# A change to a kernel

A Trainium2 kernel in Tile for eight cores. Each change is traced through the code before it is run; then its result is given, and at the end why.

## The inputs

From the reference program:

~~~python
D_MODEL = 1024
BATCH = 1
SEQ = 512
DEPTH = 2
EXPAND = 2
BRANCH = EXPAND * D_MODEL
N_HEADS = 16
QK_HALF = 64
V_DIM = 2 * QK_HALF
QK_WIDTH = N_HEADS * 2 * QK_HALF
N_MIXERS = 2
CHUNK = 128
SGU_GROUPS = 16
SGU_GROUP_DIM = BRANCH // SGU_GROUPS
N_BUCKETS = 32
MAX_DISTANCE = 128
Q_BLOCK = 128
EPS = 1e-6
N_ATTN = (DEPTH + 1) // 2
N_SGU = DEPTH // 2
kernel_name = "hybrid_diffattn_chunked_sgu"
_drawn_inputs = setup_float32
def setup_float32(seed: int = 0) -> dict:
    key = jax.random.key(0)
    ks = jax.random.split(key, 17)
    f32 = jnp.float32
    n = lambda k, shape, s: jax.random.normal(k, shape, f32) * s
    return {
        "x": n(ks[0], (BATCH, SEQ, D_MODEL), 1.0),
        "rel_bias": n(ks[1], (N_BUCKETS, N_HEADS), 0.5),
        "attn_norm": 1.0 + n(ks[2], (N_ATTN, D_MODEL), 0.02),
        "attn_w_in": n(ks[3], (N_ATTN, D_MODEL, 2 * QK_WIDTH + 2 * BRANCH), D_MODEL ** -0.5),
        "attn_lam_q1": n(ks[4], (N_ATTN, QK_HALF), 0.1),
        "attn_lam_k1": n(ks[5], (N_ATTN, QK_HALF), 0.1),
        "attn_lam_q2": n(ks[6], (N_ATTN, QK_HALF), 0.1),
        "attn_lam_k2": n(ks[7], (N_ATTN, QK_HALF), 0.1),
        "attn_subln": 1.0 + n(ks[8], (N_ATTN, V_DIM), 0.02),
        "attn_w_out": n(ks[9], (N_ATTN, BRANCH, D_MODEL), BRANCH ** -0.5),
        "sgu_norm": 1.0 + n(ks[10], (N_SGU, D_MODEL), 0.02),
        "sgu_w_in": n(ks[11], (N_SGU, D_MODEL, 3 * BRANCH), D_MODEL ** -0.5),
        "sgu_v_norm": 1.0 + n(ks[12], (N_SGU, BRANCH), 0.02),
        "sgu_w_s": n(ks[13], (N_SGU, SGU_GROUPS, CHUNK, CHUNK), CHUNK ** -0.5),
        "sgu_b_s": 1.0 + n(ks[14], (N_SGU, SGU_GROUPS, CHUNK), 0.02),
        "sgu_w_out": n(ks[15], (N_SGU, BRANCH, D_MODEL), BRANCH ** -0.5),
        "final_norm": 1.0 + n(ks[16], (D_MODEL,), 0.02),
    }
def setup_float32(seed=0):
    import zlib
    import numpy as np
    out = dict(_drawn_inputs(seed))
    spreads = {}
    factors = {'attn_lam_k1': 3.421,
     'attn_lam_q2': 3.625,
     'attn_subln': 5.257,
     'sgu_norm': 3.438,
     'sgu_v_norm': 8.0,
     'sgu_b_s': 6.214,
     'final_norm': 2.856}
    for name, (base, spread) in spreads.items():
        noise = np.random.default_rng([zlib.crc32(name.encode()), seed]).standard_normal(out[name].shape)
        drawn = base * np.exp(spread * noise) if base else spread * noise
        out[name] = __import__('jax').numpy.asarray(drawn.astype(out[name].dtype))
    for name, factor in factors.items():
        out[name] = (out[name] * factor).astype(out[name].dtype)
    return out
def setup_inputs():
    return {k: jnp.asarray(v).astype(jnp.bfloat16) for k, v in setup_float32(0).items()}
~~~

## The kernel

This version passes the check below. Lines that stand in the diff are not repeated here, as marked.

~~~python
import math
import numpy as np
import concourse.bass as bass
from concourse import mybir
AF = mybir.ActivationFunctionType
OP = mybir.AluOpType
AX = mybir.AxisListType
BF = mybir.dt.bfloat16
F32 = mybir.dt.float32
CORE = ("core_a", "core_b", "hbm")
ALL = [list(range(8))]
EPS = 1e-6
def input_shard_spec():
    return {
        "rel_bias": (None, CORE),
        "sgu_v_norm": (None, CORE),
        "sgu_w_s": (None, CORE, None, None),
        "sgu_b_s": (None, CORE, None),
    }
def _bucket(n):
    if n < 16:
        return n
    big = 16 + int(np.float32(np.log(np.float32(n) / np.float32(16))) / np.float32(math.log(8.0)) * np.float32(16))
    return min(big, 31)
def kernel(tc, ins, outs):
    nc = tc.nc
    V, S, G, T, SP = nc.vector, nc.scalar, nc.gpsimd, nc.tensor, nc.sync
    import ml_dtypes
    cst = np.zeros((128, 512), np.float32)
    cst[:, 0:128] = np.eye(128)
    cst[:, 128:256] = np.eye(128)[::-1]
    cst[:, 256:384] = np.triu(np.ones((128, 128)))
    cst[:, 384:512] = 1.0
    oh = np.zeros((33, 640), np.float32)
    for j in range(640):
        n = 511 - j
        if n >= 0:
            oh[_bucket(n), j] = 1.0
        else:
            oh[32, j] = 1.0
    cst_d = nc.inline_tensor(cst.astype(ml_dtypes.bfloat16), name="cst_tab")
    oh_d = nc.inline_tensor(oh.astype(ml_dtypes.bfloat16), name="oh_tab")
    rb_d = nc.dram_tensor("rb_scratch", [2, 640], BF)
    with tc.sbuf_pool(name="sb", bufs=1) as sb, tc.sbuf_pool(name="wk", bufs=3) as wk, \
         tc.psum_pool(name="psA", bufs=3) as psA, tc.psum_pool(name="psB", bufs=2) as psB, \
         tc.psum_pool(name="psC", bufs=2) as psC, tc.psum_pool(name="psD", bufs=1) as psD:
        def t(name, shape, dt=BF):
            return sb.tile(shape, dt, name=name)
        yA = [t(f"yA{h}", [128, 8, 64]) for h in range(2)]
        hA = [t(f"hA{i}", [128, 4, 8, 64]) for i in range(2)]
        vss = t("vss", [128, 8, 4], F32)
        zA = [t(f"zA{h}", [128, 8, 64]) for h in range(2)]
        fin_all = t("fin_all", [64, 8, 1024])
        shared = [*yA, *hA, vss, *zA, fin_all]
        with tc.collective(replica_groups=ALL, shared_outs=[s[:] for s in shared], sems=8) as cc:
            sem = iter(cc.sems)
            def a2a(dst, src):
                s = next(sem)
                inc = cc.remote_dma_broadcast_einops(dst[:], src, remote_sem=s, rearrange="R p (S f) -> S p R f")
                cc.wait_inc(s, inc, acquire=[dst[:]])
            def ag(dst, src, pat="R p f -> S p R f"):
# ... lines 62 to 151 stand in the diff
            V.tensor_reduce(ls[:], lp[:], AX.X, OP.add)
            le = t("le", [1, 2], F32)
            S.activation(le[:], ls[:], AF.Exp)
            nl1 = t("nl1", [1, 1], F32)
            lam_init = 0.8 - 0.6 * math.exp(0.0)
            V.tensor_tensor(nl1[:], le[:, 1:2], le[:, 0:1], OP.subtract)
# ... lines 158 to 180 stand in the diff
                    for k in range(8):
                        T.matmul(pj[:, (s - 2) * 256:(s - 1) * 256], hT[:, k, b * 128:(b + 1) * 128], w[:, s, k, :],
                                 start=(k == 0), stop=(k == 7))
                V.tensor_copy(vs[:, b, :], pj[:, 0:256])
                th = wk.tile([128, 256], F32, name="th")
                S.activation(th[:], pj[:, 256:512], AF.Tanh, scale=0.5)
                V.scalar_tensor_tensor(sg[:, b, :], th[:], 1.0, pj[:, 256:512], OP.add, OP.mult)
            nm = t("nm", [128, 2, 4, 2], F32)
            ll = t("ll", [128, 2, 4, 2], F32)
# ... lines 190 to 195 stand in the diff
                Ps[h, i] = P
                for f in range(2):
                    sp = psA.tile([128, 512], F32, name="sp", tag="A")
                    lo, hi = 64 * f, 64 * f + 64
                    T.matmul(sp[:, 0:n], Jm, Gb[:, h, 512 - n:512], start=True, stop=False)
# ... lines 201 to 214 stand in the diff
                    T.matmul(pt[:, j * 128:(j + 1) * 128], P[:, 1, j * 128:(j + 1) * 128], dg[:], start=False, stop=True)
                aT = wk.tile([128, 512], BF, name="aT")
                if i % 2 == 0:
# ... lines 218 to 308 stand in the diff
                T.transpose(wtp[:, g * 128:(g + 1) * 128], wsr[:, g, :], ident)
                V.tensor_tensor(wT[:, g, :], wtp[:, g * 128:(g + 1) * 128], triT, OP.mult)
            bB = t("bB", [128, 256])
            bp = psB.tile([128, 256], F32, name="bp", tag="B")
            T.matmul(bp[:], ones[0:1, :], bsr[:], start=True, stop=True)
            V.tensor_scalar(bB[:], bp[:], 0.5, None, OP.mult)
            gv = t("gv", [128, 2], F32)
# ... lines 316 to 324 stand in the diff
                        T.matmul(acc[:, o * 64:(o + 1) * 64], wt[:, r, h, o * 128:(o + 1) * 128], act[:, r, :],
                                 start=(r == 0), stop=(r == 7))
            xTf = xT[:].rearrange("p k f -> p (k f)")
            acc0 = psA.tile([128, 512], F32, name="acc0", tag="A")
            outproj(acc0, wo, yA[0], 0)
            x1p = wk.tile([128, 512], F32, name="x1p", tag="th2")
            V.tensor_tensor(x1p[:], acc0[:], xTf, OP.add)
# ... lines 332 to 350 stand in the diff
                                r1f[:].unsqueeze(1).broadcast_to([128, 4, 64]), OP.mult)
# ... lines 352 to 375 stand in the diff
                gp = psB.tile([128, 512], F32, name="gp", tag="B")
                for k in range(8):
                    T.matmul(gp[:], w2[:, 2, k, g * 128:(g + 1) * 128], hsl(k, 0, 8), start=(k == 0), stop=(k == 7))
                th = wk.tile([128, 512], F32, name="th2")
                S.activation(th[:], gp[:], AF.Tanh, scale=0.5)
                m = wk.tile([128, 512], BF, name="mm")
                V.scalar_tensor_tensor(m[:], th[:], 1.0, gp[:], OP.add, OP.mult)
                up = psB.tile([128, 512], F32, name="up", tag="B")
                for k in range(8):
                    T.matmul(up[:], w2[:, 0, k, g * 128:(g + 1) * 128], hsl(k, 0, 8), start=(k == 0), stop=(k == 7))
                V.tensor_tensor(m2[g][:], up[:], m[:], OP.mult)
# ... lines 387 to 393 stand in the diff
                                           bB[:, g * 128:(g + 1) * 128], OP.mult, OP.add)
                return yb
            def zout(g, yb):
                V.tensor_tensor(zT[g][:], yb[:].rearrange("p b f -> p (b f)"), m2[g][:], OP.mult)
                a2a(zA[g], zT[g][:])
            gate_u(0)
            y0 = mix(0)
            zout(0, y0)
            y1 = mix(1)
            gate_u(1)
            zout(1, y1)
            acc2 = psA.tile([128, 512], F32, name="acc2", tag="A")
            outproj(acc2, wp, zA[0], 0)
            x2p = wk.tile([128, 512], F32, name="x2p", tag="th2")
            V.tensor_tensor(x2p[:], acc2[:], x1[:], OP.add)
            acc3 = psA.tile([128, 512], F32, name="acc3", tag="A")
            outproj(acc3, wp, zA[1], 1)
            x2 = wk.tile([128, 512], F32, name="x2", tag="th2")
            V.tensor_tensor(x2[:], acc3[:], x2p[:], OP.add)
            sq2 = wk.tile([128, 512], BF, name="sq2", tag="mm")
            S.activation(sq2[:], x2[:], AF.Square)
# ... lines 415 to 431 stand in the diff
~~~

## The check

Each version is built for the chip and then run in the instruction-level simulator with its race detector on. The run must end, and the outputs must be finite and agree with the reference within bounds. A version can fail by a data race, a semaphore race, a deadlock, NaN or inf, wrong values, a read of memory that it has not written, or a refusal by the build. The simulator fills memory that was never written with NaN and refuses most reads of bytes that still belong to an earlier tile. Tile gives a tile its slot at its first write; tiles of one tag take their slots in the order in which the code first writes them, while other ready work may be reordered; a deadlock over slots is found when the kernel is built.

## Change 1, to the kernel above

~~~diff
--- before.py
+++ after.py
@@ -62,90 +62,103 @@
                 s = next(sem)
                 inc = cc.remote_dma_broadcast_einops(dst[:], src, remote_sem=s, repeat=pat)
                 cc.wait_inc(s, inc, acquire=[dst[:]])
+            pid = SP.partition_id()
+            ms_ = tc.manual_schedule(engines={mybir.EngineType.PE})
+            ms_.__enter__()
             jkt = t("jkt", [128, 1024])
-            pid = SP.partition_id()
             xs = t("xs", [128, 4, 1024])
             for i in range(4):
                 S.dma_start(out=xs[:, i, :], in_=ins["x"][0, i * 128:(i + 1) * 128, :])
-            C = t("C", [128, 512])
-            SP.dma_start(out=C[:], in_=cst_d[:])
-            ident, Jm, triT, ones = C[:, 0:128], C[:, 128:256], C[:, 256:384], C[:, 384:512]
-            grow = t("grow", [27, 128])
-            SP.dma_start(out=grow[0:8, :], in_=ins["attn_norm"][0].rearrange("(k p) -> k p", p=128))
-            wi = ins["attn_w_in"][0].rearrange("(k p) (s c) -> p k s c", p=128, c=256)
-            w = t("w", [128, 4, 8, 256])
-            for s in range(2):
-                SP.dma_start(out=w[:, s, :, :], in_=wi[:, :, bass.ds(pid + 8 * s, 1), :])
-            SP.dma_start(out=grow[8:16, :], in_=ins["sgu_norm"][0].rearrange("(k p) -> k p", p=128))
-            SP.dma_start(out=grow[16:24, :], in_=ins["final_norm"].rearrange("(k p) -> k p", p=128))
-            SP.dma_start(out=grow[24:25, :], in_=ins["attn_subln"][:, :])
-            SP.dma_start(out=grow[25:27, :], in_=ins["sgu_v_norm"][0].rearrange("(k p) -> k p", p=128))
+            C = t("C", [128, 384])
+            SP.dma_start(out=C[:], in_=cst_d[:, 0:384])
+            ident, Jm, triT = C[:, 0:128], C[:, 128:256], C[:, 256:384]
             ohs = t("ohs", [33, 640])
             SP.dma_start(out=ohs[:], in_=oh_d[:])
             tab = t("tab", [33, 2])
             V.memset(tab[32:33, :], -1e30)
             SP.dma_start(out=tab[0:32, :], in_=ins["rel_bias"][:, :])
+            grow = t("grow", [27, 128])
+            G.dma_start(out=grow[0:8, :], in_=ins["attn_norm"][0].rearrange("(k p) -> k p", p=128))
+            wi = ins["attn_w_in"][0].rearrange("(k p) (s c) -> p k s c", p=128, c=256)
+            w = t("w", [128, 4, 8, 256])
+            def load_w(s, a, b):
+                return SP.dma_start(out=w[:, s, a:b, :], in_=wi[:, a:b, bass.ds(pid + 8 * s, 1), :])
+            load_w(0, 0, 4)
+            load_w(0, 4, 8)
+            load_w(1, 0, 8)
+            ones = t("ones", [128, 128])
+            G.memset(ones[:], 1.0)
+            rsb = t("rsb", [2, 640])
+            for a, b in ((0, 512), (512, 640)):
+                rp = psB.tile([128, 512], F32, name="rp", tag="B")
+                T.matmul(rp[0:2, 0:b - a], tab[:, :], ohs[:, a:b], start=True, stop=True)
+                V.tensor_copy(rsb[:, a:b], rp[0:2, 0:b - a])
+            load_w(2, 0, 8)
+            load_w(3, 0, 8)
+            SP.dma_start(out=rb_d[:, :], in_=rsb[:])
+            Gb = t("Gb", [128, 2, 512])
+            SP.dma_start(out=Gb[:], in_=bass.AP(rb_d, 0, [[1, 128], [640, 2], [1, 512]]))
             lv = t("lv", [1, 4, 64])
-            for i, nm in enumerate(["attn_lam_q1", "attn_lam_q2", "attn_lam_k1", "attn_lam_k2"]):
-                SP.dma_start(out=lv[:, i, :], in_=ins[nm][:, :])
+            for i, nm_ in enumerate(["attn_lam_q1", "attn_lam_q2", "attn_lam_k1", "attn_lam_k2"]):
+                G.dma_start(out=lv[:, i, :], in_=ins[nm_][:, :])
+            G.dma_start(out=grow[8:16, :], in_=ins["sgu_norm"][0].rearrange("(k p) -> k p", p=128))
+            G.dma_start(out=grow[16:24, :], in_=ins["final_norm"].rearrange("(k p) -> k p", p=128))
+            G.dma_start(out=grow[24:25, :], in_=ins["attn_subln"][:, :])
+            G.dma_start(out=grow[25:27, :], in_=ins["sgu_v_norm"][0].rearrange("(k p) -> k p", p=128))
             xm = t("xm", [64, 1024])
-            for s in range(2, 4):
-                SP.dma_start(out=w[:, s, :, :], in_=wi[:, :, bass.ds(pid + 8 * s, 1), :])
             SP.dma_start(out=xm[:], in_=ins["x"][0].rearrange("(r p) d -> p r d", p=64)[:, bass.ds(pid, 1), :])
-            wsr = t("wsr", [128, 2, 128])
-            SP.dma_start(out=wsr[:], in_=ins["sgu_w_s"][0].rearrange("g t s -> t g s"))
-            bsr = t("bsr", [1, 256])
-            SP.dma_start(out=bsr[:], in_=ins["sgu_b_s"][:, :, :].rearrange("o g t -> o (g t)"))
             wo = t("wo", [128, 8, 2, 1024])
             wod = ins["attn_w_out"][0].rearrange("(r h p) d -> p r h d", p=128, h=2)
             for h in range(2):
                 for q in range(2):
                     SP.dma_start(out=wo[:, q * 4:q * 4 + 4, h, :], in_=wod[:, q * 4:q * 4 + 4, h, :])
+            wsr = t("wsr", [128, 2, 128])
+            SP.dma_start(out=wsr[:], in_=ins["sgu_w_s"][0].rearrange("g t s -> t g s"))
+            bsr = t("bsr", [1, 256])
+            SP.dma_start(out=bsr[:], in_=ins["sgu_b_s"][:, :, :].rearrange("o g t -> o (g t)"))
             si = ins["sgu_w_in"][0].rearrange("(k p) (s c) -> p k s c", p=128, c=256)
             w2 = t("w2", [128, 3, 8, 256])
             for s in (1, 2, 0):
                 SP.dma_start(out=w2[:, s, :, :], in_=si[:, :, bass.ds(pid + 8 * s, 1), :])
             wp = t("wp", [128, 8, 2, 1024])
             wpd = ins["sgu_w_out"][0].rearrange("(r h p) d -> p r h d", p=128, h=2)
-            for h in range(2):
-                for q in range(4):
-                    SP.dma_start(out=wp[:, q * 2:q * 2 + 2, h, :], in_=wpd[:, q * 2:q * 2 + 2, h, :])
-            mhalf = t("mhalf", [128, 64], F32)
-            G.memset(mhalf[:], -0.5)
-            def rsq(out, in_):
-                n = in_.shape[-1]
-                G.tensor_tensor(out, in_, mhalf[0:in_.shape[0], 0:n], OP.pow)
-            ss = t("ss", [128, 4], F32)
-            rs = t("rs", [128, 4], F32)
-            xn = t("xn", [128, 4, 1024])
-            hT = t("hT", [128, 8, 512])
-            for i in range(4):
-                jk = jkt
-                S.activation(jk[:, :], xs[:, i, :], AF.Square, accum_out=ss[:, i:i + 1])
-                ms = wk.tile([128, 1], F32, name="ms")
-                V.tensor_scalar(ms[:], ss[:, i:i + 1], 1.0 / 1024, EPS, OP.mult, OP.add)
-                rsq(rs[:, i:i + 1], ms[:])
-                V.tensor_scalar(xn[:, i, :], xs[:, i, :], rs[:, i:i + 1], None, OP.mult)
-            gps = psB.tile([128, 27], BF, name="gps", tag="B")
+            I32 = mybir.dt.int32
+            def newton(out, x, shape, tag):
+                y = wk.tile(shape, F32, name="nwy", tag=tag + "y")
+                a = wk.tile(shape, F32, name="nwa", tag=tag + "a")
+                V.tensor_scalar(y[:].bitcast(I32), x.bitcast(I32), -0.5, float(0x5f3759df), OP.mult, OP.add)
+                for it in range(2):
+                    V.scalar_tensor_tensor(a[:], y[:], -0.5, y[:], OP.mult, OP.mult)
+                    V.tensor_tensor(a[:], a[:], x, OP.mult)
+                    V.scalar_tensor_tensor(out if it == 1 else y[:], a[:], 1.5, y[:], OP.add, OP.mult)
+            def warm(n, cols=128):
+                for _ in range(n):
+                    wt_ = psA.tile([128, 512], F32, name="warm", tag="A")
+                    T.matmul(wt_[:, 0:cols], warmt[:, 0:128], warmt[:, 0:cols], start=True, stop=True)
+            warmt = t("warmt", [128, 512])
+            V.memset(warmt[:], 0.0)
+            warm(24)
+            gps = psB.tile([128, 8], BF, name="gps", tag="B")
             T.transpose(gps[:, 0:8], grow[0:8, :], ident[0:8, 0:8])
             gc = t("gc", [128, 27], F32)
             V.tensor_copy(gc[:, 0:8], gps[:, 0:8])
-            for k in range(8):
-                tp = psB.tile([128, 512], BF, name="tp", tag="B")
-                for i in range(4):
-                    T.transpose(tp[:, i * 128:(i + 1) * 128], xn[:, i, k * 128:(k + 1) * 128], ident)
-                if k % 2 == 0:
-                    V.tensor_scalar(hT[:, k, :], tp[:], gc[:, k:k + 1], None, OP.mult)
-                else:
-                    S.activation(hT[:, k, :], tp[:], AF.Copy, scale=gc[:, k:k + 1])
-            rsb = t("rsb", [2, 640])
-            for a, b in ((0, 512), (512, 640)):
-                rp = psB.tile([128, 512], F32, name="rp", tag="B")
-                T.matmul(rp[0:2, 0:b - a], tab[:, :], ohs[:, a:b], start=True, stop=True)
-                V.tensor_copy(rsb[:, a:b], rp[0:2, 0:b - a])
-            SP.dma_start(out=rb_d[:, :], in_=rsb[:])
-            Gb = t("Gb", [128, 2, 512])
-            SP.dma_start(out=Gb[:], in_=bass.AP(rb_d, 0, [[1, 128], [640, 2], [1, 512]]))
+            ss = t("ss", [128, 4], F32)
+            rs = t("rs", [128, 4], F32)
+            hT = t("hT", [128, 8, 512])
+            for i in range(4):
+                S.activation(jkt[:, :], xs[:, i, :], AF.Square, accum_out=ss[:, i:i + 1])
+                ms = wk.tile([128, 1], F32, name="ms")
+                V.tensor_scalar(ms[:], ss[:, i:i + 1], 1.0 / 1024, EPS, OP.mult, OP.add)
+                newton(rs[:, i:i + 1], ms[:], [128, 1], "n1")
+                xn = wk.tile([128, 1024], BF, name="xn", bufs=2)
+                V.tensor_scalar(xn[:], xs[:, i, :], rs[:, i:i + 1], None, OP.mult)
+                tp = psC.tile([128, 8, 128], BF, name="tp", tag="C")
+                for k in range(8):
+                    T.transpose(tp[:, k, :], xn[:, k * 128:(k + 1) * 128], ident)
+                V.tensor_tensor(hT[:, 0:6, i * 128:(i + 1) * 128], tp[:, 0:6, :],
+                                gc[:, 0:6].unsqueeze(2).broadcast_to([128, 6, 128]), OP.mult)
+                for k in (6, 7):
+                    S.activation(hT[:, k, i * 128:(i + 1) * 128], tp[:, k, :], AF.Copy, scale=gc[:, k:k + 1])
             lp = t("lp", [1, 2, 64], F32)
             V.tensor_tensor(lp[:], lv[:, 0:2, :], lv[:, 2:4, :], OP.mult)
             ls = t("ls", [1, 2], F32)
@@ -158,23 +171,20 @@
             V.tensor_scalar(nl1[:], nl1[:], -lam_init, None, OP.add)
             onef = t("onef", [1, 128], F32)
             V.memset(onef[:], 1.0)
-            nlp = psB.tile([128, 1], F32, name="nlp", tag="B")
-            T.matmul(nlp[:], onef[:], nl1[:], start=True, stop=True)
             nlam = t("nlam", [128, 1], F32)
-            V.tensor_copy(nlam[:], nlp[:])
             qT = [t(f"qT{h}", [128, 512]) for h in range(2)]
             kT = [t(f"kT{h}", [128, 512]) for h in range(2)]
             vs = t("vs", [128, 4, 256])
             sg = t("sg", [128, 4, 256])
-            def proj_qk(h):
-                for s, dst in ((0, qT[h]), (1, kT[h])):
-                    pj = psB.tile([128, 512], F32, name="pj", tag="B")
-                    for k in range(8):
-                        T.matmul(pj[:], w[:, s, k, h * 128:(h + 1) * 128], hT[:, k, :], start=(k == 0), stop=(k == 7))
-                    if s == 0:
-                        S.activation(dst[:], pj[:], AF.Copy, scale=0.125)
-                    else:
-                        V.tensor_copy(dst[:], pj[:])
+            def proj(s, h):
+                dst = (qT, kT)[s][h]
+                pj = psB.tile([128, 512], F32, name="pj", tag="B")
+                for k in range(8):
+                    T.matmul(pj[:], w[:, s, k, h * 128:(h + 1) * 128], hT[:, k, :], start=(k == 0), stop=(k == 7))
+                if s == 0:
+                    S.activation(dst[:], pj[:], AF.Copy, scale=0.125)
+                else:
+                    V.tensor_copy(dst[:], pj[:])
             def proj_vg(b):
                 pj = psB.tile([128, 512], F32, name="pj", tag="B")
                 for s in (2, 3):
@@ -190,6 +200,7 @@
             rl = t("rl", [128, 2, 4, 2], F32)
             cf = t("cf", [128, 2, 4], F32)
             Ps = {}
+            dgs = {}
             def scores(h, i):
                 n = (i + 1) * 128
                 P = wk.tile([128, 2, 512], BF, name="P")
@@ -201,14 +212,19 @@
                     T.matmul(sp[:, 0:n], qT[h][lo:hi, i * 128:(i + 1) * 128], kT[h][lo:hi, 0:n], start=False, stop=True)
                     V.tensor_reduce(nm[:, h, i, f:f + 1], sp[:, 0:n], AX.X, OP.max, negate=True)
                     S.activation(P[:, f, 0:n], sp[:, 0:n], AF.Exp, bias=nm[:, h, i, f:f + 1], accum_out=ll[:, h, i, f:f + 1])
-            ops = {}
-            def attnv(h, i):
-                n = (i + 1) * 128
-                P = Ps[h, i]
                 V.reciprocal(rl[:, h, i, :], ll[:, h, i, :])
                 V.scalar_tensor_tensor(cf[:, h, i:i + 1], ll[:, h, i, 0:1], nlam[:], rl[:, h, i, 1:2], OP.mult, OP.mult)
                 dg = wk.tile([128, 128], BF, name="dg")
                 V.tensor_scalar(dg[:], ident, cf[:, h, i:i + 1], None, OP.mult)
+                dgs[h, i] = dg
+            ops = {}
+            oss = t("oss", [128, 2, 4], F32)
+            orr = t("orr", [128, 2, 4], F32)
+            yT = [t(f"yT{h}", [128, 512]) for h in range(2)]
+            aTs = {}
+            def probT(h, i):
+                n = (i + 1) * 128
+                P, dg = Ps[h, i], dgs[h, i]
                 pt = psC.tile([128, 512], F32, name="pt", tag="C")
                 for j in range(i + 1):
                     T.matmul(pt[:, j * 128:(j + 1) * 128], P[:, 0, j * 128:(j + 1) * 128], ident, start=True, stop=False)
@@ -218,91 +234,81 @@
                     V.tensor_copy(aT[:, 0:n], pt[:, 0:n])
                 else:
                     S.activation(aT[:, 0:n], pt[:, 0:n], AF.Copy)
-                if i == 0:
+                aTs[h, i] = aT
+            def av(h, i):
+                if h not in ops:
                     ops[h] = psD.tile([128, 512], F32, name="ops", tag="D")
-                o = ops[h]
+                o, aT = ops[h], aTs[h, i]
                 for j in range(i + 1):
                     T.matmul(o[:, i * 128:(i + 1) * 128], aT[:, j * 128:(j + 1) * 128], vs[:, j, h * 128:(h + 1) * 128],
                              start=(j == 0), stop=(j == i))
-            oss = t("oss", [128, 2, 4], F32)
-            orr = t("orr", [128, 2, 4], F32)
-            yT = [t(f"yT{h}", [128, 512]) for h in range(2)]
-            def finish_head(h):
-                o = ops[h]
-                for i in range(4):
-                    jk = jkt[:, 0:128]
-                    S.activation(jk[:, :], o[:, i * 128:(i + 1) * 128], AF.Square, accum_out=oss[:, h, i:i + 1])
-                r1 = rl[:, h, :, 0]
-                tm = wk.tile([128, 4], F32, name="tm")
-                V.tensor_tensor(tm[:], oss[:, h, :], r1, OP.mult)
+                S.activation(jkt[:, 0:128], o[:, i * 128:(i + 1) * 128], AF.Square, accum_out=oss[:, h, i:i + 1])
+            def stats(h, a, b):
+                r1 = rl[:, h, a:b, 0]
+                tm = wk.tile([128, b - a], F32, name="tm", tag=f"tm{b - a}")
+                V.tensor_tensor(tm[:], oss[:, h, a:b], r1, OP.mult)
                 V.tensor_tensor(tm[:], tm[:], r1, OP.mult)
                 V.tensor_scalar(tm[:], tm[:], 1.0 / 128, EPS, OP.mult, OP.add)
-                tp = wk.tile([128, 4], F32, name="tpw")
-                rsq(tp[:], tm[:])
-                V.tensor_tensor(orr[:, h, :], tp[:], r1, OP.mult)
-                yp = psC.tile([128, 512], BF, name="yp", tag="C")
-                for i in range(4):
-                    y = wk.tile([128, 128], BF, name="y")
-                    V.scalar_tensor_tensor(y[:], o[:, i * 128:(i + 1) * 128], orr[:, h, i:i + 1],
-                                           sg[:, i, h * 128:(h + 1) * 128], OP.mult, OP.mult)
-                    T.transpose(yp[:, i * 128:(i + 1) * 128], y[:], ident)
-                V.tensor_scalar(yT[h][:], yp[:], gc[:, 24:25], 0.5 * (1.0 - lam_init), OP.mult, OP.mult)
+                tq = wk.tile([128, b - a], F32, name="tq", tag=f"tq{b - a}")
+                newton(tq[:], tm[:], [128, b - a], f"n{b - a}")
+                V.tensor_tensor(orr[:, h, a:b], tq[:], r1, OP.mult)
+            yps = {}
+            def yout(h, i):
+                if h not in yps:
+                    yps[h] = psC.tile([128, 512], BF, name="yp", tag="C")
+                y = wk.tile([128, 128], BF, name="y")
+                V.scalar_tensor_tensor(y[:], ops[h][:, i * 128:(i + 1) * 128], orr[:, h, i:i + 1],
+                                       sg[:, i, h * 128:(h + 1) * 128], OP.mult, OP.mult)
+                T.transpose(yps[h][:, i * 128:(i + 1) * 128], y[:], ident)
+            def ysend(h):
+                V.tensor_scalar(yT[h][:], yps[h][:], gc[:, 24:25], 0.5 * (1.0 - lam_init), OP.mult, OP.mult)
                 a2a(yA[h], yT[h][:])
-            proj_qk(0)
+            proj(0, 0)
+            proj(1, 0)
+            nlp = psB.tile([128, 1], F32, name="nlp", tag="B")
+            T.matmul(nlp[:], onef[:], nl1[:], start=True, stop=True)
+            V.tensor_copy(nlam[:], nlp[:])
+            scores(0, 3)
+            proj(0, 1)
+            scores(0, 2)
+            proj(1, 1)
+            scores(0, 1)
+            proj_vg(0)
             scores(0, 0)
-            proj_vg(0)
-            scores(0, 1)
+            probT(0, 3)
             proj_vg(1)
-            attnv(0, 0)
-            scores(0, 2)
+            probT(0, 2)
+            scores(1, 3)
             proj_vg(2)
-            attnv(0, 1)
-            scores(0, 3)
+            probT(0, 1)
+            scores(1, 2)
             proj_vg(3)
-            attnv(0, 2)
-            proj_qk(1)
-            attnv(0, 3)
-            scores(1, 3)
-            finish_gains = psB.tile([128, 27], BF, name="gps2", tag="B")
-            T.transpose(finish_gains[:], grow[:], ident[0:27, 0:27])
-            V.tensor_copy(gc[:, 8:27], finish_gains[:, 8:27])
-            finish_head(0)
-            scores(1, 2)
-            attnv_order = [3, 2, 1, 0]
+            probT(0, 0)
+            for i in (3, 2, 1, 0):
+                av(0, i)
+            scores(1, 1)
+            probT(1, 3)
+            gp2 = psB.tile([128, 27], BF, name="gps2", tag="B")
+            T.transpose(gp2[:], grow[:], ident[0:27, 0:27])
+            V.tensor_copy(gc[:, 8:27], gp2[:, 8:27])
+            scores(1, 0)
+            stats(0, 0, 4)
+            probT(1, 2)
+            for i in range(4):
+                yout(0, i)
+            ysend(0)
+            av(1, 3)
+            probT(1, 1)
+            av(1, 2)
+            probT(1, 0)
+            av(1, 1)
+            av(1, 0)
+            stats(1, 0, 4)
             xT = t("xT", [128, 8, 64])
             xp = psB.tile([128, 512], BF, name="xp", tag="B")
             for k in range(8):
                 T.transpose(xp[:, k * 64:(k + 1) * 64], xm[:, k * 128:(k + 1) * 128], ident[0:64, 0:64])
             V.tensor_copy(xT[:].rearrange("p k f -> p (k f)"), xp[:])
-            ops[1] = None
-            o1 = psD.tile([128, 512], F32, name="ops", tag="D")
-            ops[1] = o1
-            def attnv1(i):
-                n = (i + 1) * 128
-                P = Ps[1, i]
-                V.reciprocal(rl[:, 1, i, :], ll[:, 1, i, :])
-                V.scalar_tensor_tensor(cf[:, 1, i:i + 1], ll[:, 1, i, 0:1], nlam[:], rl[:, 1, i, 1:2], OP.mult, OP.mult)
-                dg = wk.tile([128, 128], BF, name="dg")
-                V.tensor_scalar(dg[:], ident, cf[:, 1, i:i + 1], None, OP.mult)
-                pt = psC.tile([128, 512], F32, name="pt", tag="C")
-                for j in range(i + 1):
-                    T.matmul(pt[:, j * 128:(j + 1) * 128], P[:, 0, j * 128:(j + 1) * 128], ident, start=True, stop=False)
-                    T.matmul(pt[:, j * 128:(j + 1) * 128], P[:, 1, j * 128:(j + 1) * 128], dg[:], start=False, stop=True)
-                aT = wk.tile([128, 512], BF, name="aT")
-                if i % 2 == 0:
-                    V.tensor_copy(aT[:, 0:n], pt[:, 0:n])
-                else:
-                    S.activation(aT[:, 0:n], pt[:, 0:n], AF.Copy)
-                for j in range(i + 1):
-                    T.matmul(o1[:, i * 128:(i + 1) * 128], aT[:, j * 128:(j + 1) * 128], vs[:, j, 128:256],
-                             start=(j == 0), stop=(j == i))
-            attnv1(3)
-            scores(1, 1)
-            attnv1(2)
-            scores(1, 0)
-            attnv1(1)
-            attnv1(0)
-            finish_head(1)
             wT = t("wT", [128, 2, 128])
             wtp = psB.tile([128, 256], BF, name="wtp", tag="B")
             for g in range(2):
@@ -316,9 +322,12 @@
             V.tensor_scalar(gv[:], gc[:, 25:27], 0.5, None, OP.mult)
             Gs = t("Gs", [128, 8, 64])
             Gf = t("Gf", [128, 8, 64])
-            for k in range(8):
-                G.tensor_scalar(Gs[:, k, :], ones[:, 0:64], gc[:, 8 + k:9 + k], None, OP.mult)
-                G.tensor_scalar(Gf[:, k, :], ones[:, 0:64], gc[:, 16 + k:17 + k], None, OP.mult)
+            for o_, c0 in ((Gs, 8), (Gf, 16)):
+                V.tensor_copy(o_[:], gc[:, c0:c0 + 8].unsqueeze(2).broadcast_to([128, 8, 64]))
+            warm(10)
+            for i in range(4):
+                yout(1, i)
+            ysend(1)
             def outproj(acc, wt, act, h):
                 for o in range(8):
                     for r in range(8):
@@ -332,19 +341,24 @@
             acc1 = psA.tile([128, 512], F32, name="acc1", tag="A")
             outproj(acc1, wo, yA[1], 1)
             x1 = t("x1", [128, 512], F32)
-            V.tensor_tensor(x1[:], acc1[:], x1p[:], OP.add)
+            last_x1 = V.tensor_tensor(x1[:], acc1[:], x1p[:], OP.add)
+            for h in range(2):
+                for q in range(4):
+                    d_ = SP.dma_start(out=wp[:, q * 2:q * 2 + 2, h, :], in_=wpd[:, q * 2:q * 2 + 2, h, :])
+                    if h == 0:
+                        tc.add_manual_dep(d_.ins, last_x1.ins.name, mybir.DependencyInfo(
+                            mybir.DependencyClass.Sync, mybir.DependencyReason.DATA), reason="keep the link free")
             sq = wk.tile([128, 512], BF, name="sq", tag="mm")
             S.activation(sq[:], x1[:], AF.Square)
             xg = wk.tile([128, 512], BF, name="xg", tag="mm")
             V.tensor_tensor(xg[:], x1[:], Gs[:].rearrange("p k f -> p (k f)"), OP.mult)
             sps = psB.tile([128, 64], F32, name="sps", tag="B")
             for k in range(8):
-                T.matmul(sps[:], ones, sq[:, k * 64:(k + 1) * 64], start=(k == 0), stop=(k == 7))
+                T.matmul(sps[:], ones[:], sq[:, k * 64:(k + 1) * 64], start=(k == 0), stop=(k == 7))
             m1 = t("m1", [128, 64], F32)
             V.tensor_scalar(m1[:], sps[:], 1.0 / 1024, EPS, OP.mult, OP.add)
-            r1t = t("r1t", [128, 1, 64], BF)
             r1f = t("r1f", [128, 64], F32)
-            rsq(r1f[:], m1[:])
+            newton(r1f[:], m1[:], [128, 64], "n64")
             h2 = t("h2", [128, 8, 64])
             for i in range(2):
                 V.tensor_tensor(h2[:, i * 4:i * 4 + 4, :], xg[:].rearrange("p (k f) -> p k f", f=64)[:, i * 4:i * 4 + 4, :],
@@ -352,24 +366,23 @@
                 ag(hA[i], h2[:, i * 4:i * 4 + 4, :], "R p k f -> S p k R f")
             def hsl(k, r0, r1):
                 return hA[k // 4][:, k % 4, r0:r1, :].rearrange("p r f -> p (r f)")
+            warm(30)
             vr = t("vr", [128, 4, 256])
             vsum = t("vsum", [128, 4], F32)
             for b in range(4):
                 vp = psA.tile([128, 256], F32, name="vp", tag="A")
                 for k in range(8):
                     T.matmul(vp[:], hsl(k, 2 * b, 2 * b + 2), w2[:, 1, k, :], start=(k == 0), stop=(k == 7))
-                jk = jkt[:, 0:256]
-                S.activation(jk[:, :], vp[:], AF.Square, accum_out=vsum[:, b:b + 1])
+                S.activation(jkt[:, 0:256], vp[:], AF.Square, accum_out=vsum[:, b:b + 1])
                 V.tensor_copy(vr[:, b, :], vp[:])
             ag(vss, vsum[:])
             vst = t("vst", [128, 4], F32)
             V.tensor_reduce(vst[:], vss[:].rearrange("p r b -> p b r"), AX.X, OP.add)
             V.tensor_scalar(vst[:], vst[:], 1.0 / 2048, EPS, OP.mult, OP.add)
             vrs = t("vrs", [128, 4], F32)
-            rsq(vrs[:], vst[:])
-            vn = vr
+            newton(vrs[:], vst[:], [128, 4], "n4")
             for b in range(4):
-                V.tensor_scalar(vn[:, b, :], vr[:, b, :], vrs[:, b:b + 1], None, OP.mult)
+                V.tensor_scalar(vr[:, b, :], vr[:, b, :], vrs[:, b:b + 1], None, OP.mult)
             zT = [t(f"zT{g}", [128, 512]) for g in range(2)]
             m2 = [t(f"m2{g}", [128, 512]) for g in range(2)]
             def gate_u(g):
@@ -387,7 +400,7 @@
             def mix(g):
                 yp = psC.tile([128, 512], F32, name="yps", tag="C")
                 for b in range(4):
-                    T.matmul(yp[:, b * 128:(b + 1) * 128], vn[:, b, g * 128:(g + 1) * 128], wT[:, g, :], start=True, stop=True)
+                    T.matmul(yp[:, b * 128:(b + 1) * 128], vr[:, b, g * 128:(g + 1) * 128], wT[:, g, :], start=True, stop=True)
                 yb = t(f"yb{g}", [128, 4, 128])
                 for b in range(4):
                     V.scalar_tensor_tensor(yb[:, b, :], yp[:, b * 128:(b + 1) * 128], gv[:, g:g + 1],
@@ -415,17 +428,18 @@
             x2g = wk.tile([128, 512], BF, name="x2g", tag="mm")
             V.tensor_tensor(x2g[:], x2[:], Gf[:].rearrange("p k f -> p (k f)"), OP.mult)
             sp2 = psB.tile([64, 1], F32, name="sp2", tag="B")
+            fp = psC.tile([64, 1024], BF, name="fp", tag="C")
             for k in range(8):
                 T.matmul(sp2[:], sq2[:, k * 64:(k + 1) * 64], ones[:, 0:1], start=(k == 0), stop=(k == 7))
-            fp = psC.tile([64, 1024], BF, name="fp", tag="C")
             for k in range(8):
                 T.transpose(fp[:, k * 128:(k + 1) * 128], x2g[:, k * 64:(k + 1) * 64], ident)
             m3 = t("m3", [64, 1], F32)
             V.tensor_scalar(m3[:], sp2[:], 1.0 / 1024, EPS, OP.mult, OP.add)
             r3 = t("r3", [64, 1], F32)
-            rsq(r3[:], m3[:])
+            newton(r3[:], m3[:], [64, 1], "n1b")
             fin = xm
             V.tensor_scalar(fin[:, 0:512], fp[:, 0:512], r3[:], None, OP.mult)
             S.activation(fin[:, 512:1024], fp[:, 512:1024], AF.Copy, scale=r3[:])
             ag(fin_all, fin[:])
+            ms_.__exit__(None, None, None)
         SP.dma_start(out=outs[0][0].rearrange("(r p) d -> p r d", p=64), in_=fin_all[:])
~~~

### Trace

Step 1. The hunks in order.
- Start: PE enters `tc.manual_schedule`. `C` shrinks to 384 columns and `ones` becomes its own tile. Constant loads move to the SP and Pool queues. The `rp` work and `Gb` move up.
- `rsq` on Pool is replaced by `newton` on VectorE. `warm` adds matmuls on tag A. `xn` becomes a two-slot tile and `tp` moves to tag C.
- `proj_qk` becomes `proj(s, h)`. `nlp` moves after two projections.
- `scores` now makes `dg`. `attnv` splits into `probT` and `av`, and `finish_head` into `stats`, `yout` and `ysend`. The call order is new.
- `Gs`/`Gf` are built by VectorE. The `wp` loads go after `x1`, with a manual dependency for h = 0.
- Tail: more `newton` calls, `vn` becomes `vr`, `fp` is declared earlier.

Step 2. Constants and names. `ones` is written by `G.memset(ones[:], 1.0)`, a bf16 SBUF tile, before its readers: `bp`, `sps` and `sp2`. `ident`, `Jm` and `triT` lie in columns 0 to 383, all of which the DMA fills. `grow` rows 0:8, 8:16, 16:24, 24 and 25:27 are all loaded. The early transpose reads only rows 0:8, and `gp2` reads all 27. The old loop variable `nm` became `nm_`, and the later tile `nm` is unaffected. `load_w` covers slabs 0 to 3, with slab 0 in halves 0:4 and 4:8, so `w` is complete.

Step 3. `rb_d`: is `Gb` read before the write lands? `SP.dma_start(out=rb_d[:, :], in_=rsb[:])` precedes the read on the same queue. The Trainium skill's DMA page says one queue does not order two DMAs, so a completion wait is needed. Tile generates semaphores from the recorded RAW accesses, and the pair keeps its order. The largest index read is 127 + 640 + 511 = 1278, inside 1280.

Step 4. `newton`. `V.tensor_scalar(y[:].bitcast(I32), x.bitcast(I32), -0.5, float(0x5f3759df), ...)` converts the integer bits to fp32, so they round by at most about 64 units near 1e9. That is a relative change near 1e-5 in the seed. The value stays positive and below 2^31, so the int32 output holds it. One trip gives a = -0.5·y²·x, then (a + 1.5)·y, which is Newton's step for x^-1/2. Two trips take an error of 3.4% to about 5e-6. Every `x` passed (`ms`, `tm`, `m1`, `vst`, `m3`) is an fp32 SBUF tile, and so is every `out`. Each shape matches its tag: "n1" [128,1], "n4" [128,4] twice, "n64" [128,64], "n1b" [64,1].

Step 5. The `hT` loop. `tp` is 8·128·2 = 2048 bytes, one bank. For each i, eight transposes fill it. VectorE writes k = 0..5 with `gc[:, 0:6]` broadcast to [128,6,128], and ScalarE writes k = 6, 7. Over i = 0..3 all of `hT[:, 0:8, 0:512]` is written. Both engines read one bank; would that collide? Tile serializes a same-bank pair of two engines within a tensor. `xn` slot 0 is reused at i = 2, after the transposes of i = 0, which come earlier in PE order.

Step 6. `warm`: 24 tiles on tag A with three slots, each written and never read. Reuse is PE after PE, and `warmt` is memset first. Neither the 10-tile nor the 30-tile call touches a live accumulator, since `acc0` is first written after the former and `acc1` has its reader before the latter.

Step 7. Slots of `P` and `dg` (three each) with PE order fixed. The first three are written by scores(0,3), (0,2), (0,1). scores(0,0) asks for a fourth, yet probT(0,3), which frees the first, comes later in the code. Is that a cycle? In scores(0,0) PE only writes two `sp` tiles of tag A; the slot of `P` is needed by ScalarE's `Exp`, that of `dg` by VectorE. PE therefore goes on to probT(0,3), whose operands come from scores(0,3) and whose `pt` has a free tag C slot. Its matmuls free `P` and `dg` number one, and the `Exp` proceeds. No PE instruction between them needs the fourth `P`. Later, scores(1,3) follows probT(0,2), scores(1,2) follows probT(0,1), scores(1,1) follows probT(0,0), and scores(1,0) follows probT(1,3): each slot is freed earlier in PE order.

Step 8. `aT`, three slots: probT(0,0) asks for the fourth before av(0,3) frees the first. PE writes only `pt` there, the VectorE copy waits, and `av(0, 3)` next on PE frees the slot. `av(0, 0)`, the last, reads the fourth. For head 1, the copies for (1,3), (1,2), (1,1) reuse slots released by av(0,2), av(0,1), av(0,0). The one for (1,0) needs av(1,3), which comes earlier.

Step 9. Tags C and D. Between probT(1,2) and probT(1,1) the `yp` of head 0 takes a tag C slot after `pt` of (1,3) is copied out. probT(1,1) takes the slot of (1,2), and probT(1,0) takes the one that `ysend(0)` released. `ops[1]` on tag D (one slot) is first written by av(1,3), after `yout(0, 3)`, the last reader of `ops[0]`. That closes the single-slot question.

Step 10. Accumulation in `ops`. `start=(j == 0)` clears the written-bits of the whole bank in the quadrants. In order 3, 2, 1, 0 each group ends (`j == i`) before the next opens, and PE order is fixed, so no partial sum loses its bits. Earlier columns keep their data. The Square read between groups shares the bank, and Tile serializes it against the next matmul.

Step 11. Values. `nlam` is copied before scores(0,3), its first reader. `stats(0, 0, 4)` comes after four `av` calls and four `scores`, so `oss` and `rl` are full. `gc[:, 8:27]` is written before `ysend(0)`, `Gs`, `Gf` and `gv`. `orr` precedes `yout`. The arithmetic is that of the removed functions.

Step 12. `wp`: could the manual dependency close a cycle? The DMA is made to follow `last_x1`, which depends on `yA` and `wo`, never on `wp`. The readers of `wp` come at `acc2`. The argument order (the later instruction's `.ins`, then the earlier name) agrees with the documented form. The h = 1 loads simply have no manual dependency.

Step 13. Tail and space. PE meets `mix(0)` after `gate_u(0)`. Its operand needs `vss`, whose send comes from the earlier `vp` work, so no remote wait depends on later PE work. `fp` still takes its slot at its first transpose. SBUF falls by several KiB, because `xn` goes from 8 KiB to 4 KiB.

Step 14. Weighing. No certain fault was found. The riskiest access is the fourth `P` in scores(0,0), closed by `probT(0, 3)` needing nothing from it. What remains is how `manual_schedule` treats slots and the remote waits, which no printed line shows. The forecast is that it passes.

Verdict before the run: it passes the check (chance of passing: 80 in 100).

### Result

The version passed the check.

## Why change 1 passed

A near version deadlocked:

~~~text
concourse.bass_interp.DeadlockException: Deadlock detected!
Tile warm_789 (needed by I-790, InstMatmult from kernel.py::137) is waiting for a slot of tag 'D' of pool 'psD' (bufs=1); all of that tag's slots are held by ops_720.
Tile y_819 (needed by I-820, InstTensorScalarPtr from kernel.py::260) is waiting for a slot of tag 'y' (without tag= or offset=, a tile's tag is its name) of pool 'wk' (bufs=3); all of that tag's slots are held by y_810, y_813, y_816.
If the tiles on a line above must be live at the same time, raise bufs= for their tag or give some of them another tag.
[cut]
~~~

From that version to this one:

~~~diff
--- before.py
+++ after.py
@@ -134,5 +134,5 @@
             def warm(n, cols=128):
                 for _ in range(n):
-                    wt_ = psD.tile([128, 512], F32, name="warm", tag="D")
+                    wt_ = psA.tile([128, 512], F32, name="warm", tag="A")
                     T.matmul(wt_[:, 0:cols], warmt[:, 0:128], warmt[:, 0:cols], start=True, stop=True)
             warmt = t("warmt", [128, 512])
~~~

The place where it could most easily have broken is `warm(10)`, which stands after the last `av(1, 0)` and before `yout(1, i)`, with PE held to code order. A warm tile must not wait for anything that later PE instructions release.

The near version put it on `psD`, tag "D", one slot. There `ops[1]` still holds the slot, because its last readers are the four `scalar_tensor_tensor` calls in `yout(1, i)`. Those write `y`, four tiles on three slots, and a slot is freed by `T.transpose`, which PE reaches only after `warm(10)`. The message shows both ends: `warm_789` waits for `ops_720`, and `y_819` waits behind `y_810`, `y_813`, `y_816`. Three `y` tiles were written and the fourth read of `ops[1]` never ran.

Here `tag="A"` of `psA` has three slots. Their earlier holders are `sp` tiles, freed by the `Exp` of `scores`; the last, `scores(1, 0)`, needs a `P` slot that `probT(1, 3)` frees earlier on PE. So no later PE instruction is needed. The rule, fixed PE order against slot release, comes from the code and the message.

On a chip. No chip run of this version is shown, and a pass in the simulator leaves that open.

The trace in hindsight. The deciding step is 6, but only partly: it shows that `warm` overwrites no live accumulator, and "Reuse is PE after PE" is false for the first tiles of `warm(10)`, which wait for `Exp` readers of `sp`, and for the first tiles of `warm(30)`, two of which wait for the VectorE readers of `acc0` and `acc1`. No step counts the four `y` tiles on three slots; step 9 takes tag D only from `ops[0]` to `ops[1]`. Step 13 is false: "SBUF falls by several KiB". `xn` saves 4 KiB, but `warmt` adds 1 KiB and the `newton` tiles about 2 KiB, leaving under 2 KiB. Step 12 guesses the direction of the manual dependency. Step 1 misstates the queues: no constant load moves to SP, where `C` already was; only the `grow` and `lv` loads change queue, from SP to Pool. The result settles the doubt of step 14 for this program: slots and remote waits did not block.

To carry over. When filler matmuls are added to an engine held in code order, check that their PSUM slot's present holder is released without any later instruction of that engine, following each reader's own slot waits too.
